# A change to a kernel

A Trainium2 kernel in Tile for eight cores. Each change is traced through the code before it is run; then its result is given, and at the end why.

## The inputs

From the reference program:

~~~python
D_MODEL = 1024
BATCH = 1
SEQ = 256
DEPTH = 2
GRID_W = 64
CTX_LEN = 256
N_MIXERS = 2
D_FF = 4 * D_MODEL
CONV_WIDTH = 31
CONV_DIM = D_MODEL
MLSTM_INNER = 2 * D_MODEL
MLSTM_HEADS = 4
MLSTM_HEAD_DIM = MLSTM_INNER // MLSTM_HEADS
QKV_CONV_WIDTH = 5
CHUNK = 128
N_A = (DEPTH + 1) // 2
N_B = DEPTH // 2
ALPHA = (2 * DEPTH) ** 0.25
BETA = (8 * DEPTH) ** -0.25
LN_EPS = 1e-5
kernel_name = 'hybrid_conformer_mlstm_dit_block'
_drawn_inputs = setup_float32
def setup_float32(seed: int = 0) -> dict:
    key = jax.random.key(0)
    ks = iter(jax.random.split(key, 48))
    def nrm(shape, scale):
        return jax.random.normal(next(ks), shape, jnp.float32) * scale
    D, E, H = D_MODEL, MLSTM_INNER, MLSTM_HEADS
    i_bias = nrm((N_B, 2, H), 0.1)
    f_bias = jnp.linspace(3.0, 6.0, H)[None, None, :] + nrm((N_B, 2, H), 0.1)
    b_gate = jnp.concatenate([i_bias[:, 0], f_bias[:, 0], i_bias[:, 1], f_bias[:, 1]], axis=-1)
    return {
        'x': nrm((BATCH, SEQ, D), 1.0),
        'c': nrm((BATCH, D), 1.0),
        'ctx': nrm((BATCH, CTX_LEN, D), 1.0),
        'c_ctx': nrm((D,), 1.0),
        'ada_w': nrm((DEPTH, D, 6 * D), 0.5 * D ** -0.5),
        'ada_b': nrm((DEPTH, 6 * D), 0.02),
        'ln1_g': 1.0 + nrm((DEPTH, D), 0.05),
        'ln1_b': nrm((DEPTH, D), 0.02),
        'ln2_g': 1.0 + nrm((DEPTH, D), 0.05),
        'ln2_b': nrm((DEPTH, D), 0.02),
        'mlp_w1': nrm((DEPTH, D, D_FF), D ** -0.5),
        'mlp_w2': nrm((DEPTH, D_FF, D), BETA * D_FF ** -0.5),
        'conv_w_pw1': nrm((N_A, D, 2 * CONV_DIM), D ** -0.5),
        'conv_b_pw1': nrm((N_A, 2 * CONV_DIM), 0.02),
        'conv_w_dw': nrm((N_A, CONV_WIDTH, CONV_DIM), CONV_WIDTH ** -0.5),
        'conv_b_dw': nrm((N_A, CONV_DIM), 0.02),
        'conv_ln_g': 1.0 + nrm((N_A, CONV_DIM), 0.05),
        'conv_ln_b': nrm((N_A, CONV_DIM), 0.02),
        'conv_w_pw2': nrm((N_A, CONV_DIM, D), BETA * CONV_DIM ** -0.5),
        'conv_b_pw2': nrm((N_A, D), 0.02),
        'ml_w_up': nrm((N_B, D, 2 * E), D ** -0.5),
        'ml_w_conv': nrm((N_B, QKV_CONV_WIDTH, E), QKV_CONV_WIDTH ** -0.5),
        'ml_b_conv': nrm((N_B, E), 0.02),
        'ml_w_q': nrm((N_B, E, E), E ** -0.5),
        'ml_w_k': nrm((N_B, E, E), E ** -0.5),
        'ml_w_v': nrm((N_B, E, E), E ** -0.5),
        'ml_w_gate': nrm((N_B, 3 * E, 4 * H), (3 * E) ** -0.5),
        'ml_b_gate': b_gate,
        'ml_w_o': nrm((N_B, E, 2 * E), E ** -0.5),
        'ml_b_o': nrm((N_B, 2 * E), 0.02),
        'ml_gn_g': 1.0 + nrm((N_B, E), 0.05),
        'ml_skip': 1.0 + nrm((N_B, E), 0.05),
        'ml_w_down': nrm((N_B, E, D), BETA * E ** -0.5),
    }
def setup_float32(seed=0):
    import zlib
    import numpy as np
    out = dict(_drawn_inputs(seed))
    spreads = {}
    factors = {'ada_b': 3.146,
     'conv_b_pw1': 8.0,
     'conv_b_dw': 8.0,
     'conv_ln_g': 8.0,
     'conv_ln_b': 22.548,
     'conv_b_pw2': 8.0,
     'ml_b_conv': 8.0,
     'ml_b_o': 25.839,
     'ml_gn_g': 28.757,
     'ml_skip': 27.235}
    for name, (base, spread) in spreads.items():
        noise = np.random.default_rng([zlib.crc32(name.encode()), seed]).standard_normal(out[name].shape)
        drawn = base * np.exp(spread * noise) if base else spread * noise
        out[name] = __import__('jax').numpy.asarray(drawn.astype(out[name].dtype))
    for name, factor in factors.items():
        out[name] = (out[name] * factor).astype(out[name].dtype)
    return out
def setup_inputs():
    return {k: jnp.asarray(v).astype(jnp.bfloat16) for k, v in setup_float32(0).items()}
~~~

## The kernel

This version passes the check below. Parts that the changes do not touch are left out, as marked.

~~~python
import ml_dtypes
import numpy as np
from concourse import bass, mybir
from concourse.libnrt import (
    TRN2_NUM_CORES_PER_NODE,
    PhysicalAddress,
    get_dma_mask_from_physical,
    logical_to_physical_core_id,
)
ALL = ("core_a", "core_b", "hbm")
GROUPS = [list(range(8))]
BF = mybir.dt.bfloat16
F32 = mybir.dt.float32
OP = mybir.AluOpType
AF = mybir.ActivationFunctionType
AX = mybir.AxisListType
ALPHA = 4.0 ** 0.25
EPS = 1e-5
T = 32
ADD, MUL, SUB, MAX, MIN = OP.add, OP.mult, OP.subtract, OP.max, OP.min
def input_shard_spec():
    return {
        "c": (None, ALL),
        "c_ctx": (ALL,),
        "ada_w": (None, ALL, None),
        "mlp_w1": (None, None, ALL),
        "mlp_w2": (None, ALL, None),
# ... lines 28 to 38 left out
def kernel(tc, ins, outs):
    with (
        tc.sbuf_pool(name="sb", bufs=1) as sb,
        tc.psum_pool(name="ps", bufs=8) as pp,
    ):
        Kernel(tc, ins, outs, sb, pp).run()
class Kernel:
    def __init__(self, tc, ins, outs, sb, pp):
        self.tc, self.nc, self.ins, self.outs, self.sb, self.pp = tc, tc.nc, ins, outs, sb, pp
        self.flip = 0
        self.gate = None
    def t(self, name, shape, dt=BF, tag=None, bufs=1):
        if tag is None:
            return self.sb.tile(shape, dt, name=name)
        return self.sb.tile(shape, dt, name=name, tag=tag, bufs=bufs)
    def psum(self, dt=F32):
        return self.pp.tile([128, 512 if dt == F32 else 1024], dt, name="ps")
    def load(self, out, in_, eng=None):
        ld = (eng or self.nc.sync).dma_start(out=out, in_=in_)
        if self.gate is not None:
            self.tc.add_manual_dep(
                ld.ins,
                self.gate.ins.name,
                mybir.DependencyInfo(mybir.DependencyClass.Sync, mybir.DependencyReason.DATA),
                reason="bulk load yields the DMA queues to the exchange",
            )
        return ld
    def after_send(self):
        self.gate = self.cc.last_trigger
    def evac(self, out, in_):
        self.flip ^= 1
        if self.flip:
            self.nc.scalar.copy(out=out, in_=in_)
        else:
            self.nc.vector.tensor_copy(out=out, in_=in_)
    def tt(self, out, a, b, op, eng=None):
        (eng or self.nc.vector).tensor_tensor(out=out, in0=a, in1=b, op=op)
    def send(self, out, in_, **pattern):
        sem = self.cc.sems[self.sent]
        self.sent += 1
        inc = self.cc.remote_dma_broadcast_einops(out, in_, remote_sem=sem, **pattern)
        self.cc.wait_inc(sem, inc, acquire=[out])
    def gather(self, out, in_):
        self.send(out, in_, repeat="R p f -> S p R f")
    def a2a(self, out, in_):
        self.send(out, in_, rearrange="R p S f -> S p R f")
    def run(self):
        t = self.t
        self.ar = [t(f"ar{i}", [128, 8, n], F32) for i, n in enumerate((32, 64))] * 2
        self.cr = [t(f"cr{s}", [128, 8, T]) for s in range(2)]
        ug0, ug1 = [t(f"ug0{s}", [128, 8, 256]) for s in range(2)], [t(f"ug1{s}", [128, 8, 256], tag=f"ug1{s}") for s in range(2)]
        prr = [t(f"prr{s}", [128, 8, 256]) for s in range(2)]
        self.ug = [ug0, ug1, [None, ug0[1]]]
        self.prr = [prr, [None, prr[1]], [None, prr[0]]]
        self.og = ug0[0]
        self.xmg = [t(f"xmg{s}", [128, 8, 512]) for s in range(2)]
        self.xcg = [t(f"xcg{s}", [128, 8, 512]) for s in range(2)]
        self.gr = t("gr", [128, 8, 16], F32)
        self.sr = t("sr", [128, 1024])
        self.st7r = t("st7r", [128, 8, 4], F32)
        shared = [*self.ar[0:2], *self.cr, *ug0, *ug1, *prr, *self.xmg, *self.xcg, self.gr, self.sr, self.st7r]
        self.sent = 0
        with self.tc.collective(replica_groups=GROUPS, shared_outs=[b[:] for b in shared], sems=24) as cc:
            self.cc = cc
            E = mybir.EngineType
            with self.tc.manual_schedule(engines={E.PE, E.DVE, E.Activation}):
                self.body()
    def body(self):
        nc, t, ins = self.nc, self.t, self.ins
        V, S, P, PE = nc.vector, nc.scalar, nc.gpsimd, nc.tensor
# ... lines 109 to 113 left out
        sel[0:4] = np.tile(np.eye(4), (1, 32))
# ... lines 115 to 123 left out
        self.load(cv[:, 1:2], ins["c"][0].rearrange("(p o) -> p o", o=1), S)
        awa, awb = [t("awa0", [128, 2048], tag="wd")], [t("awb0", [128, 4096], tag="wq")]
        self.load(awa[0][:], ins["ada_w"][0][:, 0:2048])
        cb = t("cb", [128, 7, 128])
        rA, rB, rC, rL = [t(f"r{n}", [128, 128]) for n in "ABCL"]
        self.load(cb[:].rearrange("p a b -> p (a b)"), ctab[:], S)
        self.load(rA[48:79], ins["conv_w_dw"][0], S)
        self.load(rA[0:48], vec(ins["ada_b"][0:1]), S)
        self.load(rA[81:82], ins["conv_b_dw"][:], S)
        sil = t("sil", [128, 2])
        S.activation(out=sil[:], in_=cv[:], func=AF.Silu)
        ident = cb[:, 0]
        self.ident = ident
        xf = [t(f"xf{s}", [128, 2, 1024], tag="k4", bufs=3) for s in range(2)]
        xsrc = (ins["ctx"][0], ins["x"][0])
        self.load(xf[0][:], xsrc[0].rearrange("(a p) d -> p a d", p=128))
        self.load(rA[79:81], ins["conv_b_pw1"][0].rearrange("(h c) -> h c", h=2)[:, bass.ds(pid * 128, 128)])
        wp1 = t("wp1", [128, 8, 2, 128], tag="wp1")
        def load_wp1(h):
            self.load(wp1[:, :, h], ins["conv_w_pw1"][0].rearrange("(k p) (h c) -> p k h c", p=128, h=2)[:, :, h, bass.ds(pid * 128, 128)])
        load_wp1(1)
        eps = t("eps", [128, 1], F32)
        V.memset(eps[:], EPS)
        self.eps = eps
        self.nh = t("nh", [128, 2], F32)
        V.memset(self.nh[:], -0.5)
        one = t("one", [128, 128])
        V.memset(one[:], 1.0)
        pA, pB, pC, pL = [t(f"p{n}", [128, 128], F32) for n in "ABCL"]
        def params(dst, src, n):
            ps = self.psum(BF)
            PE.transpose(ps[:, 0:n], src[0:n], ident[0:n, 0:n])
            V.tensor_copy(out=dst[:, 0:n], in_=ps[:, 0:n])
        av = [t(f"av{l}", [128, 48, 2], F32) for l in range(2)]
        def ada(l, m0, m1, i):
            n = (m1 - m0) * 2
            ps = self.psum()
            for m in range(m0, m1):
                PE.matmul(ps[:, 2 * (m - m0):2 * (m - m0) + 2], (awa[l][:, m * 128:(m + 1) * 128] if m < 16 else awb[l][:, (m - 16) * 128:(m - 15) * 128]), sil[:], start=True, stop=True)
            snd = t(f"as{i}", [128, n], F32)
            V.tensor_copy(out=snd[:], in_=ps[:, 0:n])
            self.gather(self.ar[i][:], snd[:])
        def ada_sum(l, m0, m1, i):
            o = av[l][:, m0:m1]
            V.tensor_reduce(out=o, in_=self.ar[i][:].rearrange("p r (m c) -> p m c r", c=2), op=ADD, axis=AX.X)
            self.tt(o, o, (pA, pB)[l][:, m0:m1].unsqueeze(2).to_broadcast([128, m1 - m0, 2]), ADD)
        def two(ap):
            return ap.unsqueeze(2).to_broadcast([128, 8, 2])
        ada(0, 0, 16, 0)
        self.after_send()
        load_wp1(0)
        self.load(xf[1][:], xsrc[1].rearrange("(a p) d -> p a d", p=128))
        self.load(awb[0][:], ins["ada_w"][0][:, 2048:6144])
        wp2 = t("wp2", [128, 8, 1024], tag="big")
        vp2 = ins["conv_w_pw2"][0].rearrange("(k p) d -> p k d", p=128)
        self.load(wp2[:, 0:4], vp2[:, 0:4])
        self.load(wp2[:, 4:8], vp2[:, 4:8])
        xo = t("xo", [128, 2, 256])
        for s in range(2):
            self.load(xo[:, s], xsrc[s][bass.ds(pid * T, T), :].rearrange("t (m f) -> (t m) f", m=4))
        for i, n in enumerate(("conv_ln_g", "conv_ln_b", "conv_b_pw2")):
            self.load(rL[8 * i:8 * i + 8], vec(ins[n][:]))
        self.load(rB[0:48], vec(ins["ada_b"][1:2]))
        g4 = t("g4", [4, 8, 256], tag="k4", bufs=3)
        for i, n in enumerate(("ln1_g", "ln1_b", "ln2_g", "ln2_b")):
            self.load(rB[48 + 16 * i:64 + 16 * i], vec(ins[n][:]))
            self.load(g4[:, 2 * i:2 * i + 2], ins[n][:, :].rearrange("l (m f) -> m l f", m=4))
        params(pA, rA, 82)
        dg = t("dg", [128, 31, 128], tag="wv")
        for j in range(31):
            w = pA[:, 48 + j:49 + j]
            if j % 3:
                V.tensor_scalar_mul(out=dg[:, j], in0=ident, scalar1=w)
            else:
                S.activation(out=dg[:, j], in_=ident, func=AF.Copy, scale=w)
        hbg = t("hbg", [128, 1], F32)
        V.tensor_scalar_mul(out=hbg[:], in0=pA[:, 80:81], scalar1=0.5)
        cf = t("cf", [128, 6, 128], F32)
        P.tensor_copy(out=cf[:], in_=cb[:, 0:6])
        self.cf = cf
        def turn(s):
            ps = [self.psum(BF) for _ in range(2)]
            for k in range(8):
                for a in range(2):
                    PE.transpose(ps[k // 4][:, (k % 4) * 256 + a * 128:(k % 4) * 256 + (a + 1) * 128], xf[s][:, a, k * 128:(k + 1) * 128], ident)
            return ps
        sc1 = t("sc1", [128, 8, 2], F32)
        def pw1(s, px):
            u = t(f"u{s}", [128, 8, 256], tag="k4", bufs=3)
            for k in range(8):
                src = px[k // 4][:, (k % 4) * 256:(k % 4 + 1) * 256]
                if k % 2:
                    S.activation(out=u[:, k], in_=src, func=AF.Identity, scale=sc1[:, k, s:s + 1], bias=av[0][:, k, s:s + 1])
                else:
                    V.tensor_scalar(out=u[:, k], in0=src, scalar1=sc1[:, k, s:s + 1], scalar2=av[0][:, k, s:s + 1], op0=MUL, op1=ADD)
            pg, pa = self.psum(), self.psum()
            for h, p_ in ((1, pg), (0, pa)):
                for k in range(8):
                    PE.matmul(p_[:, 0:256], wp1[:, k, h], u[:, k], start=k == 0, stop=k == 7)
                if h:
                    yield
            th = t(f"th{s}", [128, 256], tag="kh", bufs=12)
            S.activation(out=th[:], in_=pg[:, 0:256], func=AF.Tanh, scale=0.5, bias=hbg[:])
            ah = t(f"ah{s}", [128, 256], tag="kh", bufs=12)
            V.tensor_scalar(out=ah[:], in0=pa[:, 0:256], scalar1=pA[:, 79:80], scalar2=0.5, op0=ADD, op1=MUL)
            glu = t(f"glu{s}", [128, 256], tag="kh", bufs=12)
            V.scalar_tensor_tensor(out=glu[:], in0=th[:], scalar=1.0, in1=ah[:], op0=ADD, op1=MUL)
            return glu
        def conv(s, glu):
            rows, L = (1, 256) if s == 0 else (4, 64)
            pc = self.psum()
            ov = pc[:, 0:256].rearrange("p (r l) -> p r l", l=L)
            iv = glu[:].rearrange("p (r l) -> p r l", l=L)
            order = [15] + [j for j in range(31) if j != 15]
            for n_, j in enumerate(order):
                d = j - 15
                a, b = max(0, -d), L - max(0, d)
                PE.matmul(ov[:, :, a:b], dg[:, j], iv[:, :, a + d:b + d], start=n_ == 0, stop=n_ == 30)
                if n_ % 10 == 9:
                    yield
            c_ = t(f"cs{s}", [128, 8, T], tag="kh", bufs=12)
            S.activation(out=c_[:].rearrange("p r t -> p (r t)"), in_=pc[:, 0:256], func=AF.Identity, bias=pA[:, 81:82])
            self.a2a(self.cr[s][:], c_[:])
            self.after_send()
        px0 = turn(0)
        ada_sum(0, 0, 16, 0)
        V.tensor_scalar_add(out=sc1[:], in0=av[0][:, 8:16], scalar1=1.0)
        glu = self.run_gen(pw1(0, px0))
        self.drain(conv(0, glu))
        px1 = turn(1)
        w1, w2 = [], []
        def load_w1(l):
            w1.append(t(f"w1{l}", [128, 8, 512], tag="w1"))
            self.load(w1[l][:], ins["mlp_w1"][l].rearrange("(k p) f -> p k f", p=128))
        def load_w2(l):
            w2.append(t(f"w2{l}", [128, 4, 1024], tag="w2"))
            self.load(w2[l][:], ins["mlp_w2"][l].rearrange("(k p) f -> p k f", p=128))
        load_w1(0)
        def glu1():
            self.glu1 = yield from pw1(1, px1)
        q1 = glu1()
        self.drain(q1, 1)
        gt = t("gt", [128, 8, 256])
        self.gt = gt
        def late_params():
            params(pB, rB, 112)
            for i in range(4):
                ps = self.psum()
                PE.matmul(ps[:], cb[0:4, 6], g4[:, 2 * i:2 * i + 2].rearrange("p a b -> p (a b)"), start=True, stop=True)
                S.copy(out=gt[:, 2 * i:2 * i + 2].rearrange("p a b -> p (a b)"), in_=ps[:])
        sc2 = t("sc2", [128, 8, 2], F32)
        G2, B2, G3, B3, G4, B4 = [t(n, [128, 8, 2], F32) for n in ("G2", "B2", "G3", "B3", "G4", "B4")]
        lnp = lambda base, l: pB[:, base + 8 * l:base + 8 * l + 8]
        g1, b1, g2, b2 = 48, 64, 80, 96
        def fold(G, B, gam, bet, sc, sh):
            V.tensor_scalar_add(out=sc2[:], in0=sc, scalar1=1.0)
            self.tt(G[:], sc2[:], two(gam), MUL)
            self.tt(B[:], sc2[:], two(bet), MUL)
            self.tt(B[:], B[:], sh, ADD)
        gb = t("gb", [128, 8, 2], F32)
        u2, hl = [None, None], [None, None]
        def lnc(s):
            ps = self.psum(BF)
            for i in range(2):
                PE.transpose(ps[:, i * 128:(i + 1) * 128], self.cr[s][:, 4 * i:4 * i + 4].rearrange("p a t -> p (a t)"), ident)
            st = self.stat(f"c{s}")
            hb = t(f"hc{s}", [128, 256], tag="kh", bufs=12)
            V.tensor_scalar(out=hb[:], in0=ps[:, 0:256], scalar1=1.0, scalar2=0.0, op0=MUL, op1=ADD, accum_out=st[:, 0:1])
            sq = t(f"sq{s}", [128, 256], tag="kh", bufs=12)
            S.activation(out=sq[:], in_=ps[:, 0:256], func=AF.Square, accum_out=st[:, 1:2])
            yield
            self.rstd(st, cf[:, 5])
            hn = t(f"hnc{s}", [128, 256], tag="kh", bufs=12)
            V.tensor_scalar(out=hn[:], in0=hb[:], scalar1=st[:, 4:5], scalar2=st[:, 5:6], op0=MUL, op1=ADD)
            yield
            ps = self.psum(BF)
            for i in range(2):
                PE.transpose(ps[:, i * 128:(i + 1) * 128], hn[:, i * 128:(i + 1) * 128], ident)
            f = t(f"fc{s}", [128, 8, T], F32, tag="k1", bufs=8)
            kb = lambda ap: ap.unsqueeze(2).to_broadcast([128, 8, T])
            self.tt(f[:], ps[:, 0:256].rearrange("p (k t) -> p k t", t=T), kb(pL[:, 0:8]), MUL)
            self.tt(f[:], f[:], kb(pL[:, 8:16]), ADD)
            sa = t(f"sa{s}", [128, 8, T], tag="kh", bufs=12)
            S.activation(out=sa[:], in_=f[:], func=AF.Silu)
            yield
            ps = self.psum()
            for m in range(8):
                for k in range(8):
                    PE.matmul(ps[:, m * T:(m + 1) * T], wp2[:, k, m * 128:(m + 1) * 128], sa[:, k], start=k == 0, stop=k == 7)
            if s == 0:
                ada_sum(0, 16, 48, 1)
                self.tt(gb[:], av[0][:, 16:24], two(pL[:, 16:24]), MUL)
            f = t(f"fy{s}", [128, 8, T], F32, tag="k1", bufs=8)
            yb = t(f"yb{s}", [128, 2, T, 4], tag="kh", bufs=12)
            self.tt(f[:], ps[:, 0:256].rearrange("p (k t) -> p k t", t=T), kb(av[0][:, 16:24, s]), MUL)
            self.tt(yb[:].rearrange("p h t m -> p m h t"), f[:].rearrange("p (m h) t -> p m h t", h=2), kb(gb[:, :, s]).rearrange("p (m h) t -> p m h t", h=2), ADD)
            if s == 0:
                fold(G2, B2, lnp(g1, 0), lnp(b1, 0), av[0][:, 32:40], av[0][:, 24:32])
            yield
            ps = self.psum(BF)
            for i in range(2):
                PE.transpose(ps[:, i * 128:(i + 1) * 128], yb[:, i].rearrange("p t m -> p (t m)"), ident)
            hl[s] = yield from self.block(f"a{s}", xo[:, s], ps, G2[:, :, s], B2[:, :, s], self.ug[0][s], 0)
        c0 = lnc(0)
        self.drain(c0, 1)
        self.drain(q1)
        params(pL, rL, 24)
        ada(0, 16, 48, 1)
        self.drain(c0, 1)
        c1 = conv(1, self.glu1)
        self.drain(c1, 1)
        self.drain(c0, 1)
        self.drain(c1, 1)
        late_params()
        self.drain(c0, 1)
        self.drain(c1)
        load_w2(0)
        self.drain(c0, 2)
        c1 = lnc(1)
        self.drain(c1, 1)
        self.drain(c0, 1)
        self.drain(c1, 3)
        self.drain(c0, 1)
        self.drain(c1)
        awa.append(t("awa1", [128, 2048], tag="wd"))
        self.load(awa[1][:], ins["ada_w"][1][:, 0:2048])
        self.load(rC[0:10], ins["ml_w_conv"][0].rearrange("t (j p) -> (t j) p", p=128))
        self.load(rC[10:12], vec(ins["ml_b_conv"][:]))
        wup = t("wup", [128, 8, 2, 256])
        for h in range(2):
            self.load(wup[:, :, h], ins["ml_w_up"][0].rearrange("(k p) (h c) -> p k h c", p=128, h=2)[:, :, h, bass.ds(pid * 256, 256)])
        wv, wk = [t(f"w{n}", [128, 16, 256], tag=f"w{n}") for n in "vk"]
        self.load(wv[:], ins["ml_w_v"][0].rearrange("(k p) c -> p k c", p=128))
        self.drain(self.mlp("m00", self.ug[0][0], w1[0], w2[0], self.prr[0][0], av[0][:, 40:48, 0]))
        self.after_send()
        awb.append(t("awb1", [128, 4096], tag="wq"))
        self.load(awb[1][:], ins["ada_w"][1][:, 2048:6144])
        ada(1, 0, 16, 2)
        ada_sum(1, 0, 16, 2)
        fold(G3, B3, lnp(g2, 0), lnp(b2, 0), av[1][:, 8:16], av[1][:, 0:8])
        params(pC, rC, 12)
        dm = t("dm", [128, 2, 5, 128], tag="dm")
        for j in range(2):
            for a in range(5):
                V.tensor_scalar_mul(out=dm[:, j, a], in0=ident, scalar1=pC[:, a * 2 + j:a * 2 + j + 1])
        def lnb(s):
            ps = yield from self.fold_in(self.prr[0][s])
            hl[s] = yield from self.block(f"b{s}", hl[s][:], ps, G3[:, :, s], B3[:, :, s], self.ug[1][s], 2, keep=s == 1)
        xco = []
        def up(s):
            ps = self.psum()
            for j in range(2):
                for k in range(8):
                    PE.matmul(ps[:, j * 256:(j + 1) * 256], wup[:, k, 0, j * 128:(j + 1) * 128], self.ug[1][s][:, :, k * T:(k + 1) * T], start=k == 0, stop=k == 7)
            xm = t(f"xm{s}", [128, 512])
            for j in range(2):
                self.evac(xm[:, j * 256:(j + 1) * 256], ps[:, j * 256:(j + 1) * 256])
            self.gather(self.xmg[s][:], xm[:])
            pc = self.psum()
            for j in range(2):
                for n_, a in enumerate((2, 0, 1, 3, 4)):
                    d = a - 2
                    lo, hi = max(0, -d), 256 - max(0, d)
                    PE.matmul(pc[:, j * 256 + lo:j * 256 + hi], dm[:, j, a], xm[:, j * 256 + lo + d:j * 256 + hi + d], start=n_ == 0, stop=n_ == 4)
            xc = t(f"xc{s}", [128, 512])
            for j in range(2):
                S.activation(out=xc[:, j * 256:(j + 1) * 256], in_=pc[:, j * 256:(j + 1) * 256], func=AF.Silu, bias=pC[:, 10 + j:11 + j])
            xco.append(xc)
            self.gather(self.xcg[s][:], xc[:])
        m1, l0 = self.mlp("m01", self.ug[0][1], w1[0], w2[0], self.prr[0][1], av[0][:, 40:48, 1]), lnb(0)
        self.drain(m1, 3)
        self.weave(l0, m1)
        self.after_send()
        self.load(wk[:], ins["ml_w_k"][0].rearrange("(k p) c -> p k c", p=128))
        up(0)
        l1 = lnb(1)
        kq = t("kq", [128, 2, 2, 512], tag="ug10")
        vT = t("vT", [128, 2, 512], tag="k2", bufs=4)
        kT, qT = kq[:, 0], kq[:, 1]
        def project(w, src, dst, s):
            ps = self.psum()
            for j in range(2):
                for kk in range(16):
                    PE.matmul(ps[:, j * 256:(j + 1) * 256], w[:, kk, j * 128:(j + 1) * 128], src[s][:, kk // 2, (kk % 2) * 256:(kk % 2) * 256 + 256], start=kk == 0, stop=kk == 15)
                    if kk % 8 == 7 and kk + j < 16:
                        yield
            self.evac(dst[:, :, s * 256:(s + 1) * 256], ps[:].rearrange("p (j t) -> p j t", j=2))
        v0 = project(wv, self.xmg, vT, 0)
        self.drain(l1, 1)
        self.drain(v0, 1)
        self.drain(l1, 1)
        self.weave(v0, l1)
        up(1)
        ha2 = hl[1]
        self.after_send()
        ada(1, 16, 48, 3)
        wq = t("wq", [128, 16, 256], tag="wq")
        self.load(wq[:], ins["ml_w_q"][0].rearrange("(k p) c -> p k c", p=128))
        wg = t("wg", [128, 3, 2, 16])
        for i in range(3):
# ... lines 424 to 444 left out
        ps = self.psum()
# ... lines 446 to 449 left out
        S.activation(out=sz[:], in_=ps[:], func=AF.Silu)
# ... lines 451 to 454 left out
        for dst, src in ((zt, sz), (xt, xco[1])):
# ... lines 456 to 470 left out
        ps = self.psum(BF)
# ... lines 472 to 477 left out
        V.tensor_scalar_mul(out=bg8[:], in0=bg[:], scalar1=0.125)
        ps = self.psum()
# ... lines 480 to 504 left out
        def out_gate():
            for tau in range(2):
                PE.matmul(po[tau][:], one[0:1, :], bo[:], start=True, stop=False)
                for kk in range(16):
                    PE.matmul(po[tau][:], self.xmg[1][:, kk // 2, (kk % 2) * 256 + tau * 128:(kk % 2) * 256 + (tau + 1) * 128], wo[:, kk].rearrange("p d c -> p (d c)"), start=False, stop=kk == 15)
                    if kk % 4 == 3:
                        yield
        y = self.attention(cb, ident, one, pm, Vx, sS, po, out_gate(), mb, Am, Bz)
        self.drain(self.reduce_out(lambda p_, m, k: PE.matmul(p_, wd[:, k, m * 128:(m + 1) * 128], y[:, k], start=k == 0, stop=k == 1), "dn", self.prr[1][1], av[1][:, 16:24, 1]))
        ps = self.run_gen(self.fold_in(self.prr[1][1]))
        h3 = self.run_gen(self.block("d1", ha2[:], ps, G4[:, :, 1], B4[:, :, 1], self.ug[2][1], 1))
        self.drain(self.mlp("m11", self.ug[2][1], w1[1], w2[1], self.prr[2][1], av[1][:, 40:48, 1]))
        ps = self.run_gen(self.fold_in(self.prr[2][1]))
# ... lines 518 to 521 left out
    def drain(self, gen, n=1000):
        for _ in range(n):
            try:
                next(gen)
            except StopIteration:
                return
    def run_gen(self, gen):
        while True:
            try:
                next(gen)
            except StopIteration as stop:
                return stop.value
    def weave(self, *gens):
        gens = list(gens)
        while gens:
            for g in list(gens):
                try:
                    next(g)
                except StopIteration:
                    gens.remove(g)
    def stat(self, name):
        return self.t(f"st_{name}", [128, 12], F32, tag="st", bufs=4)
    def rstd(self, st, blk):
        nc = self.nc
        V = nc.vector
        ps = self.psum()
        nc.tensor.matmul(ps[:, 0:2], blk, st[:, 0:2], start=True, stop=True)
        r, nm, nv, v = [st[:, i:i + 1] for i in (4, 5, 6, 7)]
        V.tensor_scalar(out=nv, in0=ps[:, 0:1], scalar1=ps[:, 0:1], scalar2=ps[:, 1:2], op0=MUL, op1=SUB)
        V.scalar_tensor_tensor(out=v, in0=nv, scalar=0.0, in1=self.eps[:], op0=MIN, op1=SUB, reverse1=True)
        nc.gpsimd.tensor_tensor(out=r, in0=v, in1=self.nh[:, 0:1], op=OP.pow)
        V.tensor_scalar(out=nm, in0=ps[:, 0:1], scalar1=r, scalar2=-1.0, op0=MUL, op1=MUL)
    def block(self, name, base, ps, G, B, ug, gi, keep=True):
        nc, t = self.nc, self.t
        V, S, P, PE = nc.vector, nc.scalar, nc.gpsimd, nc.tensor
        l, gi = (gi % 2, gi) if gi < 2 else (gi - 2, gi)
        gam, bet = (self.gt[:, l], self.gt[:, 2 + l]) if gi < 2 else (self.gt[:, 4 + l], self.gt[:, 6 + l])
        h = t(f"h_{name}", [128, 256], F32, tag="k1", bufs=8)
        st = self.stat(name)
        V.scalar_tensor_tensor(out=h[:], in0=base, scalar=ALPHA, in1=ps[:, 0:256], op0=MUL, op1=ADD, accum_out=st[:, 0:1])
        sq = t(f"q_{name}", [128, 256], tag="kh", bufs=12)
        S.activation(out=sq[:], in_=h[:], func=AF.Square, accum_out=st[:, 1:2])
        yield
        self.rstd(st, self.cf[:, 4])
        r, nm = st[:, 4:5], st[:, 5:6]
        if ug is None:
            hf = t(f"hf_{name}", [128, 256], F32, tag="k1", bufs=8)
            V.tensor_scalar(out=hf[:], in0=h[:], scalar1=r, scalar2=nm, op0=MUL, op1=ADD)
            self.tt(hf[:], hf[:], gam, MUL)
            ob = t(f"ob_{name}", [128, 256])
            self.tt(ob[:], hf[:], bet, ADD)
            self.gather(self.og[:], ob[:])
            return None
        hn = t(f"hn_{name}", [128, 256], tag="kh", bufs=12)
        V.tensor_scalar(out=hn[:], in0=h[:], scalar1=r, scalar2=nm, op0=MUL, op1=ADD)
        yield
        pt = self.psum(BF)
        for i in range(2):
            PE.transpose(pt[:, i * 128:(i + 1) * 128], hn[:, i * 128:(i + 1) * 128], self.ident)
        u = t(f"u_{name}", [128, 8, T], tag="u", bufs=3)
        f = t(f"uf_{name}", [128, 8, T], F32, tag="k1", bufs=8)
        kv = lambda ap: ap.unsqueeze(2).to_broadcast([128, 8, T]).rearrange("p (m h) t -> p m h t", h=2)
        fv = f[:].rearrange("p (m h) t -> p m h t", h=2)
        self.tt(fv, pt[:, 0:256].rearrange("p (h t m) -> p m h t", h=2, m=4), kv(G), MUL)
        self.tt(u[:].rearrange("p (m h) t -> p m h t", h=2), fv, kv(B), ADD)
        self.gather(ug[:], u[:].rearrange("p k t -> p (k t)"))
        self.after_send()
        if not keep:
            return None
        yield
        hl = t(f"hl_{name}", [128, 256], F32, tag="ha", bufs=3)
        S.activation(out=hl[:], in_=h[:], func=AF.Identity, scale=r, bias=nm)
        P.tensor_tensor(out=hl[:], in0=hl[:], in1=gam, op=MUL)
        P.tensor_tensor(out=hl[:], in0=hl[:], in1=bet, op=ADD)
        return hl
    def mlp(self, name, ug, w1, w2, prr, gate):
        nc, t = self.nc, self.t
        hid = t(f"hid_{name}", [128, 4, 256], tag="k2", bufs=4)
        for f in range(4):
            if f % 2 == 0:
                ps = self.psum()
            p_ = ps[:, (f % 2) * 256:(f % 2) * 256 + 256]
            for k in range(8):
                nc.tensor.matmul(p_, w1[:, k, f * 128:(f + 1) * 128], ug[:, :, k * T:(k + 1) * T], start=k == 0, stop=k == 7)
            rl = t(f"rl_{name}{f}", [128, 256], tag="kh", bufs=12)
            nc.scalar.activation(out=rl[:], in_=p_, func=AF.Relu)
            self.tt(hid[:, f], rl[:], rl[:], MUL)
            yield
        yield from self.reduce_out(lambda p_, m, k: nc.tensor.matmul(p_, w2[:, k, m * 128:(m + 1) * 128], hid[:, k], start=k == 0, stop=k == 3), name, prr, gate, 4)
    def reduce_out(self, mm, name, prr, gate, nk=2):
        prs = self.t(f"prs_{name}", [128, 8, 2, T, 4], tag="k4", bufs=3)
        for mp in range(4):
            ps = self.psum()
            for c in range(2):
                m = mp * 2 + c
                for k in range(nk):
                    mm(ps[:, c * 256:(c + 1) * 256], m, k)
                dst, src = prs[:, :, m % 2, :, m // 2], ps[:, c * 256:(c + 1) * 256].rearrange("p (r t) -> p r t", t=T)
                if c:
                    self.nc.scalar.activation(out=dst, in_=src, func=AF.Copy, scale=gate[:, m:m + 1])
                else:
                    self.nc.vector.tensor_scalar_mul(out=dst, in0=src, scalar1=gate[:, m:m + 1])
            if mp < 3:
                yield
        self.a2a(prr[:], prs[:].rearrange("p r h t m -> p r (h t m)"))
    def fold_in(self, prr):
        ps = self.psum()
        for i in range(2):
            for r in range(8):
                self.nc.tensor.matmul(ps[:, i * 128:(i + 1) * 128], prr[:, r, i * 128:(i + 1) * 128], self.ident, start=r == 0, stop=r == 7)
        return ps
        yield
    def pair_send(self, dst, src):
        tc, cc = self.tc, self.cc
        sem = cc.sems[self.sent]
        self.sent += 1
        inc = None
        for arm in tc.SwitchCoreId([mybir.EngineType.Pool], n=TRN2_NUM_CORES_PER_NODE):
            me = arm.logical % 8
            peer = arm.logical - me + (me ^ 1)
# ... lines 642 to 646 left out
            inc = n
            cc.remote_dma(dst[:], src[:], remote_sem=sem, pid=pa.pnc, routing_id=pa.rid, dma_engine_mask=mask)
        cc.wait_inc(sem, inc, acquire=[dst[:]])
    def attention(self, cb, ident, one, pm, Vx, sS, po, og, mb, Am, Bz):
        nc, t = self.nc, self.t
        V, S, P, PE = nc.vector, nc.scalar, nc.gpsimd, nc.tensor
# ... lines 653 to 661 left out
        G = t("G", [128, 4, 4], F32)
        V.tensor_reduce(out=G[:].rearrange("p a b -> p (a b)"), in_=self.gr[:].rearrange("p r f -> p f r"), op=ADD, axis=AX.X)
# ... lines 664 to 667 left out
        V.scalar_tensor_tensor(out=ab[:], in0=gf, scalar=-1.0, in1=gf, op0=MUL, op1=MIN)
        S.activation(out=ab[:], in_=ab[:], func=AF.Exp)
        S.activation(out=ab[:], in_=ab[:], func=AF.Ln, bias=1.0)
        V.scalar_tensor_tensor(out=lf[:], in0=gf, scalar=0.0, in1=ab[:], op0=MIN, op1=SUB)
        ex = t("ex", [128, 4, 2], F32)
        V.memset(ex[:], 0.0)
        V.tensor_copy(out=ex[:, 1, 0:1], in_=lf[:, 0, 0:1])
        V.tensor_copy(out=ex[:, 0, 1:2], in_=lf[:, 1, 1:2])
        self.tt(ex[:, 2], lf[:, 0], lf[:, 1], ADD)
        self.tt(ex[:, 3, 0:1], ex[:, 2, 0:1], lf[:, 2, 0:1], ADD)
        V.tensor_copy(out=ex[:, 3, 1:2], in_=ex[:, 2, 1:2])
# ... lines 679 to 686 left out
        V.tensor_copy(out=Fc[:].rearrange("p a b -> p (a b)"), in_=pf[:, 0:8])
# ... lines 688 to 690 left out
        V.tensor_scalar_add(out=Bs[:], in0=Bc[:], scalar1=float(np.log(512.0 ** -0.5)))
        lsc = t("lsc", [128, 1], F32)
        V.memset(lsc[:], float(np.log(512.0 ** -0.5)))
        self.drain(og, 1)
        mx = t("mx", [128, 2, 512], F32, tag="wp1")
        Sb = t("Sb", [128, 1024], tag="k2", bufs=4)
        pb = []
        for d in range(2):
            p_ = self.psum()
            for i, tau in enumerate((0, 1, 2, 3) if d == 0 else (1, 0, 3, 2)):
                PE.matmul(p_[:, i * 128:(i + 1) * 128], Bc[:, d, tau:tau + 1].to_broadcast([128, 128]), idf if d == 0 else jf, start=True, stop=True)
            V.tensor_tensor_scan(out=mx[:, d], data0=p_[:], data1=zer[:].to_broadcast([128, 512]), initial=0.0, op0=MAX, op1=MAX)
            if d == 0:
                for half in range(2):
                    self.tt(Sb[:, half * 512:(half + 1) * 512], sS[:, half * 512:(half + 1) * 512], self.sr[:, half * 512:(half + 1) * 512], ADD)
        Mx = [mx[:, 0, 256:512], mx[:, 1, 511:255:-1]]
        self.drain(og, 1)
        Ws, e4 = [], []
        m4 = t("m4", [128, 2, 2], F32)
        for d in range(2):
            pt_ = [t(f"P{d}{i}", [128, 2, 256], tag="k1", bufs=8) for i in range(2)]
            W = t(f"W{d}", [128, 4, 256], tag="k2", bufs=4)
            M = Mx[d]
# ... lines 714 to 719 left out
            for kap in (0, 1):
                S.activation(out=pt_[0][:, kap], in_=M, func=AF.Exp, scale=-1.0, bias=Bs[:, d, kap:kap + 1])
            for kap in (2, 3):
                q0 = (kap - 2) * 128
                S.activation(out=pt_[1][:, kap - 2, q0:q0 + 128], in_=dia[kap][:], func=AF.Exp, scale=-1.0, bias=lsc[:])
            kf, q0 = (2, 128) if d == 0 else (3, 0)
            S.activation(out=pt_[1][:, kf - 2, q0:q0 + 128], in_=M[:, q0:q0 + 128], func=AF.Exp, scale=-1.0, bias=Bs[:, d, kf:kf + 1])
            self.tt(W[:, 0:2].rearrange("p a b -> p (a b)"), Sb[:, 0:512], pt_[0][:].rearrange("p a b -> p (a b)"), MUL)
            self.tt(W[:, kf], Sb[:, kf * 256:(kf + 1) * 256], pt_[1][:, kf - 2], MUL)
            ko = 5 - kf
            qo = (ko - 2) * 128
            self.tt(W[:, ko, qo:qo + 128], Sb[:, ko * 256 + qo:ko * 256 + qo + 128], pt_[1][:, ko - 2, qo:qo + 128], MUL)
            Ws.append(W)
            if d:
                mrow = t("mrow", [1, 256], F32, tag="k1", bufs=8)
                V.tensor_copy(out=mrow[:], in_=mx[0:1, 1, 511:255:-1])
            pm4 = self.psum()
            for tau in range(2):
                row = mx[0:1, 0, 256 + tau * 128:384 + tau * 128] if d == 0 else mrow[:, tau * 128:(tau + 1) * 128]
                PE.matmul(pm4[:, tau:tau + 1], row, onef[0:1, 0:1], start=True, stop=True)
            self.tt(m4[:, d], pm4[:, 0:2], Fc[:, d, 2:4], ADD)
            self.drain(og, 1)
        self.drain(og)
        S.activation(out=m4[:], in_=m4[:], func=AF.Exp, scale=-1.0, bias=ln2[:])
        S.preload_act_table_set("exp_and_others")
        ot = t("ot", [128, 2, 512], tag="dm")
        for tau in range(2):
            S.activation(out=ot[:, tau], in_=po[tau][:], func=AF.Tanh, scale=0.5)
            V.tensor_scalar_add(out=ot[:, tau], in0=ot[:, tau], scalar1=1.0)
        den = t("den", [128, 2, 2], F32)
        hp = [t(f"hp{tau}", [128, 2, 256], tag="k1", bufs=8) for tau in range(2)]
        hs = t("hs", [128, 2, 256], tag="k1", bufs=8)
        s7c = t("s7c", [128, 2, 2], F32)
        for d in range(2):
            nums = []
            for tau in range(2):
                ks = [0, 1, 2, 3] if tau == 1 - d else [0, 1, 2 + tau]
                ps = self.psum()
                for i, kap in enumerate(ks):
                    PE.matmul(ps[:, 0:257], Ws[d][:, kap, tau * 128:(tau + 1) * 128], Vx[:, kap, 0:257], start=i == 0, stop=i == len(ks) - 1)
                nums.append(ps)
                V.tensor_scalar(out=den[:, d, tau:tau + 1], in0=ps[:, 256:257], scalar1=-1.0, scalar2=ps[:, 256:257], op0=MUL, op1=MAX)
            self.tt(den[:, d], den[:, d], m4[:, d], MAX)
            V.reciprocal(out=den[:, d], in_=den[:, d])
            for tau in range(2):
                S.activation(out=hp[tau][:, d], in_=nums[tau][:, 0:256], func=AF.Copy, scale=den[:, d, tau:tau + 1])
                self.tt(hp[tau][:, d], hp[tau][:, d], ot[:, tau, d * 256:(d + 1) * 256], MUL)
        sq = t("hsq", [128, 256], tag="kh", bufs=12)
        for tau in range(2):
            V.scalar_tensor_tensor(out=hs[:, tau], in0=hp[tau][:, 0], scalar=1.0, in1=hp[tau][:, 1], op0=MUL, op1=ADD, accum_out=s7c[:, 0, tau:tau + 1])
            S.activation(out=sq[:], in_=hs[:, tau], func=AF.Square, accum_out=s7c[:, 1, tau:tau + 1])
        s7 = t("s7", [128, 8, 4], F32)
        self.tt(s7[:], s7c[:].rearrange("p a b -> p (a b)").unsqueeze(1).to_broadcast([128, 8, 4]), pm[:].unsqueeze(2).to_broadcast([128, 8, 4]), MUL)
        self.a2a(self.st7r[:], s7[:])
        tot = t("tot", [128, 4], F32)
        V.tensor_reduce(out=tot[:], in_=self.st7r[:].rearrange("p r f -> p f r"), op=ADD, axis=AX.X)
        V.tensor_scalar_mul(out=tot[:], in0=tot[:], scalar1=1.0 / 512)
# ... lines 777 to 781 left out
        V.scalar_tensor_tensor(out=m2[:], in0=m2[:], scalar=0.0, in1=self.eps[:].to_broadcast([128, 2]), op0=MIN, op1=SUB, reverse1=True)
        P.tensor_tensor(out=rr[:, 0:2], in0=m2[:], in1=self.nh[:], op=OP.pow)
        V.scalar_tensor_tensor(out=rr[:, 2:4], in0=mu, scalar=-1.0, in1=rr[:, 0:2], op0=MUL, op1=MUL)
        y1 = t("y1", [128, 2, 256], tag="k1", bufs=8)
        y = t("y", [128, 2, 256], tag="k1", bufs=8)
        ps = self.psum(BF)
# ... lines 788 to 796 left out
        V.tensor_copy(out=y[:].rearrange("p j t -> p (j t)"), in_=ps[:, 0:512])
        return y
~~~

## The check

Each version is built for the chip and then run in the instruction-level simulator with its race detector on. The run must end, and the outputs must be finite and agree with the reference within bounds. A version can fail by a data race, a semaphore race, a deadlock, NaN or inf, wrong values, a read of memory that it has not written, or a refusal by the build. The simulator fills memory that was never written with NaN and refuses most reads of bytes that still belong to an earlier tile. Tile gives a tile its slot at its first write; tiles of one tag take their slots in the order in which the code first writes them, while other ready work may be reordered; a deadlock over slots is found when the kernel is built.

## Change 1, to the kernel above

~~~diff
--- before.py
+++ after.py
@@ -58,13 +58,13 @@
         if self.gate is not None:
             self.tc.add_manual_dep(
                 ld.ins,
-                self.gate.ins.name,
+                self.gate.name,
                 mybir.DependencyInfo(mybir.DependencyClass.Sync, mybir.DependencyReason.DATA),
                 reason="bulk load yields the DMA queues to the exchange",
             )
         return ld
     def after_send(self):
-        self.gate = self.cc.last_trigger
+        self.gate = self.last_src
     def evac(self, out, in_):
         self.flip ^= 1
         if self.flip:
@@ -74,6 +74,8 @@
     def tt(self, out, a, b, op, eng=None):
         (eng or self.nc.vector).tensor_tensor(out=out, in0=a, in1=b, op=op)
     def send(self, out, in_, **pattern):
+        E = mybir.EngineType
+        self.last_src = next(i for i in reversed(self.nc.cur_bb.bb.instructions) if i.engine in (E.DVE, E.Activation))
         sem = self.cc.sems[self.sent]
         self.sent += 1
         inc = self.cc.remote_dma_broadcast_einops(out, in_, remote_sem=sem, **pattern)
@@ -141,7 +143,6 @@
         wp1 = t("wp1", [128, 8, 2, 128], tag="wp1")
         def load_wp1(h):
             self.load(wp1[:, :, h], ins["conv_w_pw1"][0].rearrange("(k p) (h c) -> p k h c", p=128, h=2)[:, :, h, bass.ds(pid * 128, 128)])
-        load_wp1(1)
         eps = t("eps", [128, 1], F32)
         V.memset(eps[:], EPS)
         self.eps = eps
@@ -171,6 +172,7 @@
             return ap.unsqueeze(2).to_broadcast([128, 8, 2])
         ada(0, 0, 16, 0)
         self.after_send()
+        load_wp1(1)
         load_wp1(0)
         self.load(xf[1][:], xsrc[1].rearrange("(a p) d -> p a d", p=128))
         self.load(awb[0][:], ins["ada_w"][0][:, 2048:6144])
@@ -190,12 +192,16 @@
             self.load(g4[:, 2 * i:2 * i + 2], ins[n][:, :].rearrange("l (m f) -> m l f", m=4))
         params(pA, rA, 82)
         dg = t("dg", [128, 31, 128], tag="wv")
-        for j in range(31):
-            w = pA[:, 48 + j:49 + j]
-            if j % 3:
-                V.tensor_scalar_mul(out=dg[:, j], in0=ident, scalar1=w)
-            else:
-                S.activation(out=dg[:, j], in_=ident, func=AF.Copy, scale=w)
+        order = [15] + [j for j in range(31) if j != 15]
+        def build_dg(n0, n1):
+            for n_ in range(n0, n1):
+                j = order[n_]
+                w = pA[:, 48 + j:49 + j]
+                if n_ % 3:
+                    V.tensor_scalar_mul(out=dg[:, j], in0=ident, scalar1=w)
+                else:
+                    S.activation(out=dg[:, j], in_=ident, func=AF.Copy, scale=w)
+        build_dg(0, 12)
         hbg = t("hbg", [128, 1], F32)
         V.tensor_scalar_mul(out=hbg[:], in0=pA[:, 80:81], scalar1=0.5)
         cf = t("cf", [128, 6, 128], F32)
@@ -216,12 +222,17 @@
                     S.activation(out=u[:, k], in_=src, func=AF.Identity, scale=sc1[:, k, s:s + 1], bias=av[0][:, k, s:s + 1])
                 else:
                     V.tensor_scalar(out=u[:, k], in0=src, scalar1=sc1[:, k, s:s + 1], scalar2=av[0][:, k, s:s + 1], op0=MUL, op1=ADD)
+            yield
+            if s == 0:
+                build_dg(12, 22)
             pg, pa = self.psum(), self.psum()
             for h, p_ in ((1, pg), (0, pa)):
                 for k in range(8):
                     PE.matmul(p_[:, 0:256], wp1[:, k, h], u[:, k], start=k == 0, stop=k == 7)
                 if h:
                     yield
+            if s == 0:
+                build_dg(22, 31)
             th = t(f"th{s}", [128, 256], tag="kh", bufs=12)
             S.activation(out=th[:], in_=pg[:, 0:256], func=AF.Tanh, scale=0.5, bias=hbg[:])
             ah = t(f"ah{s}", [128, 256], tag="kh", bufs=12)
@@ -234,7 +245,6 @@
             pc = self.psum()
             ov = pc[:, 0:256].rearrange("p (r l) -> p r l", l=L)
             iv = glu[:].rearrange("p (r l) -> p r l", l=L)
-            order = [15] + [j for j in range(31) if j != 15]
             for n_, j in enumerate(order):
                 d = j - 15
                 a, b = max(0, -d), L - max(0, d)
@@ -249,8 +259,14 @@
         ada_sum(0, 0, 16, 0)
         V.tensor_scalar_add(out=sc1[:], in0=av[0][:, 8:16], scalar1=1.0)
         glu = self.run_gen(pw1(0, px0))
-        self.drain(conv(0, glu))
+        k0 = conv(0, glu)
+        self.drain(k0, 1)
         px1 = turn(1)
+        def glu1():
+            self.glu1 = yield from pw1(1, px1)
+        q1 = glu1()
+        self.drain(q1, 1)
+        self.drain(k0)
         w1, w2 = [], []
         def load_w1(l):
             w1.append(t(f"w1{l}", [128, 8, 512], tag="w1"))
@@ -259,14 +275,10 @@
             w2.append(t(f"w2{l}", [128, 4, 1024], tag="w2"))
             self.load(w2[l][:], ins["mlp_w2"][l].rearrange("(k p) f -> p k f", p=128))
         load_w1(0)
-        def glu1():
-            self.glu1 = yield from pw1(1, px1)
-        q1 = glu1()
         self.drain(q1, 1)
         gt = t("gt", [128, 8, 256])
         self.gt = gt
         def late_params():
-            params(pB, rB, 112)
             for i in range(4):
                 ps = self.psum()
                 PE.matmul(ps[:], cb[0:4, 6], g4[:, 2 * i:2 * i + 2].rearrange("p a b -> p (a b)"), start=True, stop=True)
@@ -328,13 +340,13 @@
         self.drain(c0, 1)
         self.drain(q1)
         params(pL, rL, 24)
+        self.drain(c0, 1)
         ada(0, 16, 48, 1)
-        self.drain(c0, 1)
         c1 = conv(1, self.glu1)
         self.drain(c1, 1)
         self.drain(c0, 1)
         self.drain(c1, 1)
-        late_params()
+        params(pB, rB, 112)
         self.drain(c0, 1)
         self.drain(c1)
         load_w2(0)
@@ -342,30 +354,42 @@
         c1 = lnc(1)
         self.drain(c1, 1)
         self.drain(c0, 1)
-        self.drain(c1, 3)
-        self.drain(c0, 1)
-        self.drain(c1)
         awa.append(t("awa1", [128, 2048], tag="wd"))
         self.load(awa[1][:], ins["ada_w"][1][:, 0:2048])
         self.load(rC[0:10], ins["ml_w_conv"][0].rearrange("t (j p) -> (t j) p", p=128))
         self.load(rC[10:12], vec(ins["ml_b_conv"][:]))
+        self.drain(c1, 2)
+        self.drain(c0, 1)
+        self.drain(c1, 1)
+        late_params()
+        m0 = self.mlp("m00", self.ug[0][0], w1[0], w2[0], self.prr[0][0], av[0][:, 40:48, 0])
+        self.drain(m0, 1)
+        self.drain(c1, 1)
+        self.drain(m0, 1)
+        self.drain(c1, 1)
+        self.drain(m0, 2)
+        self.drain(c1, 1)
+        self.drain(m0, 1)
+        self.drain(c1)
         wup = t("wup", [128, 8, 2, 256])
         for h in range(2):
             self.load(wup[:, :, h], ins["ml_w_up"][0].rearrange("(k p) (h c) -> p k h c", p=128, h=2)[:, :, h, bass.ds(pid * 256, 256)])
         wv, wk = [t(f"w{n}", [128, 16, 256], tag=f"w{n}") for n in "vk"]
         self.load(wv[:], ins["ml_w_v"][0].rearrange("(k p) c -> p k c", p=128))
-        self.drain(self.mlp("m00", self.ug[0][0], w1[0], w2[0], self.prr[0][0], av[0][:, 40:48, 0]))
-        self.after_send()
-        awb.append(t("awb1", [128, 4096], tag="wq"))
-        self.load(awb[1][:], ins["ada_w"][1][:, 2048:6144])
         ada(1, 0, 16, 2)
-        ada_sum(1, 0, 16, 2)
-        fold(G3, B3, lnp(g2, 0), lnp(b2, 0), av[1][:, 8:16], av[1][:, 0:8])
         params(pC, rC, 12)
         dm = t("dm", [128, 2, 5, 128], tag="dm")
         for j in range(2):
             for a in range(5):
-                V.tensor_scalar_mul(out=dm[:, j, a], in0=ident, scalar1=pC[:, a * 2 + j:a * 2 + j + 1])
+                w = pC[:, a * 2 + j:a * 2 + j + 1]
+                if a % 2:
+                    V.tensor_scalar_mul(out=dm[:, j, a], in0=ident, scalar1=w)
+                else:
+                    S.activation(out=dm[:, j, a], in_=ident, func=AF.Copy, scale=w)
+        self.drain(m0)
+        self.after_send()
+        awb.append(t("awb1", [128, 4096], tag="wq"))
+        self.load(awb[1][:], ins["ada_w"][1][:, 2048:6144])
         def lnb(s):
             ps = yield from self.fold_in(self.prr[0][s])
             hl[s] = yield from self.block(f"b{s}", hl[s][:], ps, G3[:, :, s], B3[:, :, s], self.ug[1][s], 2, keep=s == 1)
@@ -391,8 +415,17 @@
             xco.append(xc)
             self.gather(self.xcg[s][:], xc[:])
         m1, l0 = self.mlp("m01", self.ug[0][1], w1[0], w2[0], self.prr[0][1], av[0][:, 40:48, 1]), lnb(0)
-        self.drain(m1, 3)
-        self.weave(l0, m1)
+        self.drain(m1, 1)
+        ada_sum(1, 0, 16, 2)
+        fold(G3, B3, lnp(g2, 0), lnp(b2, 0), av[1][:, 8:16], av[1][:, 0:8])
+        self.drain(m1, 2)
+        self.drain(l0, 1)
+        self.drain(m1, 1)
+        self.drain(l0, 1)
+        self.drain(m1, 2)
+        self.drain(l0, 1)
+        self.drain(m1)
+        self.drain(l0)
         self.after_send()
         self.load(wk[:], ins["ml_w_k"][0].rearrange("(k p) c -> p k c", p=128))
         up(0)
@@ -598,9 +631,7 @@
         nc, t = self.nc, self.t
         hid = t(f"hid_{name}", [128, 4, 256], tag="k2", bufs=4)
         for f in range(4):
-            if f % 2 == 0:
-                ps = self.psum()
-            p_ = ps[:, (f % 2) * 256:(f % 2) * 256 + 256]
+            p_ = self.psum()[:, 0:256]
             for k in range(8):
                 nc.tensor.matmul(p_, w1[:, k, f * 128:(f + 1) * 128], ug[:, :, k * T:(k + 1) * T], start=k == 0, stop=k == 7)
             rl = t(f"rl_{name}{f}", [128, 256], tag="kh", bufs=12)
@@ -611,12 +642,12 @@
     def reduce_out(self, mm, name, prr, gate, nk=2):
         prs = self.t(f"prs_{name}", [128, 8, 2, T, 4], tag="k4", bufs=3)
         for mp in range(4):
-            ps = self.psum()
             for c in range(2):
                 m = mp * 2 + c
+                ps = self.psum()
                 for k in range(nk):
-                    mm(ps[:, c * 256:(c + 1) * 256], m, k)
-                dst, src = prs[:, :, m % 2, :, m // 2], ps[:, c * 256:(c + 1) * 256].rearrange("p (r t) -> p r t", t=T)
+                    mm(ps[:, 0:256], m, k)
+                dst, src = prs[:, :, m % 2, :, m // 2], ps[:, 0:256].rearrange("p (r t) -> p r t", t=T)
                 if c:
                     self.nc.scalar.activation(out=dst, in_=src, func=AF.Copy, scale=gate[:, m:m + 1])
                 else:
@@ -730,6 +761,9 @@
             qo = (ko - 2) * 128
             self.tt(W[:, ko, qo:qo + 128], Sb[:, ko * 256 + qo:ko * 256 + qo + 128], pt_[1][:, ko - 2, qo:qo + 128], MUL)
             Ws.append(W)
+            self.drain(og, 1)
+        self.drain(og)
+        for d in range(2):
             if d:
                 mrow = t("mrow", [1, 256], F32, tag="k1", bufs=8)
                 V.tensor_copy(out=mrow[:], in_=mx[0:1, 1, 511:255:-1])
@@ -738,8 +772,6 @@
                 row = mx[0:1, 0, 256 + tau * 128:384 + tau * 128] if d == 0 else mrow[:, tau * 128:(tau + 1) * 128]
                 PE.matmul(pm4[:, tau:tau + 1], row, onef[0:1, 0:1], start=True, stop=True)
             self.tt(m4[:, d], pm4[:, 0:2], Fc[:, d, 2:4], ADD)
-            self.drain(og, 1)
-        self.drain(og)
         S.activation(out=m4[:], in_=m4[:], func=AF.Exp, scale=-1.0, bias=ln2[:])
         S.preload_act_table_set("exp_and_others")
         ot = t("ot", [128, 2, 512], tag="dm")
~~~

### Trace

1. Hunks in the diff's order.
   - `load`, `after_send`, `send`: loads are gated on the latest DVE or Activation instruction before a send (`self.last_src`), no longer on the trigger.
   - `load_wp1(1)` moves behind the first send and becomes gated.
   - `dg` (tag "wv", 31 slices) is built in three parts, in `order`.
   - `pw1` gains a yield after `u` and calls `build_dg`; `order` leaves `conv`.
   - `conv(0)` becomes `k0`, interleaved with `turn(1)` and `q1`.
   - `params(pB, rB, 112)` leaves `late_params` and takes its old place; `late_params` (writes `gt`, reads `g4`) moves later.
   - `ada(0, 16, 48, 1)` moves after one step of `c0`.
   - `mlp("m00")` interleaves with `c1`; `ada_sum(1, ...)` and the G3/B3 fold move into the m01 stretch; half of `dm` goes to Activation.
   - `mlp` and `reduce_out` take one PSUM tile per 256 columns.
   - `attention`: the `pm4` matmuls move into a second loop after `og` is drained.

2. Gate. In `ada`, `V.tensor_copy(out=snd[:], ...)` precedes `self.gather`, so the reversed search returns that copy. `send` sets `last_src` before any `after_send()` runs, and the first `load` calls still see `self.gate` as None. Does the dependency go forward? The gate instruction is traced before the load that names it, so the edge points forward. A DMA issued on the scalar queue may also match `E.Activation`, but for the first gate the newest match is the DVE copy. Closed by `self.last_src = next(i for i in reversed(...))` sitting at the top of `send`.

3. `wp1`. Both halves are now loaded after `ada(0, 0, 16, 0)`. The first reader is `PE.matmul(p_[:, 0:256], wp1[:, k, h], ...)` in `pw1(0)`, traced later. The order is write, then read.

4. `dg`. `build_dg(0, 12)` covers `order[0]` = 15, `order[1]` = 0, through `order[11]` = 10. `build_dg(12, 22)` covers 11 to 14, then 16 to 21; the last call covers 22 to 30. All 31 are covered. `self.run_gen(pw1(0, px0))` runs both inner calls before `k0` is created, and `pA` columns 48 to 78 come from `params(pA, rA, 82)` earlier. `ident` times a [128,1] scalar is the old operand form on both engines. Every slice is written before `conv` reads it.

5. `k0` and `q1`, PSUM. `drain(k0, 1)` reaches the yield at `n_ == 9` with `pc` open; `turn(1)` opens two tiles; `q1` writes `u1` and stops at the new yield. Three tiles are live, under eight. `u1` uses "k4" with three slots: xf0, xf1, g4, u0, u1 in order. u0 follows xf0's release after `turn(0)`; for u1, xf1 is finished by `turn(1)`, traced before it. `q1` then takes one step to `pg` and finishes in `drain(q1)`. No cycle appears.

6. `pB`. Does the fold for G2 find it? Yields of `lnc`: 1 after `sq`, 2 after `hn`, 3 after `sa`, 4 after `yb` and `fold(G2, ...)`. Then come `block`'s yields: 5 after `sq`, 6 after `hn`, 7 after the send (with `keep`), and then the tail. Calls on `c0`: one (to 1), one (to 2) before `ada(0, 16, 48, 1)`, one (to 3), then `params(pB, rB, 112)`, then one (to 4). The fold comes after the write, and `ada_sum(0, 16, 48, 1)` comes after its send. Fine.

7. `gt`. Does `late_params` still precede every reader? Continue counting `c0`: `self.drain(c0, 2)` takes it to 6. After `c1 = lnc(1); self.drain(c1, 1)`, `self.drain(c0, 1)` takes it to 7, just past `self.gather(ug[:], ...)` and `self.after_send()`. Seven calls in all: 1+1+1+1+2+1.
   Then come the awa1 and rC loads, `self.drain(c1, 2)`, and `self.drain(c0, 1)`. This eighth call resumes after yield 7 and runs the tail of `block("a0", ...)`:
   `S.activation(out=hl[:], in_=h[:], ...)`
   `P.tensor_tensor(out=hl[:], in0=hl[:], in1=gam, op=MUL)`
   `P.tensor_tensor(out=hl[:], in0=hl[:], in1=bet, op=ADD)`
   With `gi` = 0, `gam` is `self.gt[:, 0]` and `bet` is `self.gt[:, 2]`. Only after this, and one more step of `c1`, is `late_params()` called.

8. Who else could write `gt`? It is created by `gt = t("gt", [128, 8, 256])` after `load_w1(0)`, with its own tag and one slot. Its only printed writer is `S.copy(out=gt[:, 2 * i:2 * i + 2]...)` in `late_params`. Everything between that creation and the eighth call on `c0` is printed, so no left-out line intervenes. Is the tail skipped by `keep`? The call in `lnc` passes no `keep`, so it is True and the tail runs. In the old text `late_params()` stood before the fourth step of `c0`; now it stands after the eighth.
   Could scheduling save it? Dependencies follow tracing order, so the later `S.copy` is a write after that read, never its producer. The Pool instructions read `gt` when it has no slot and no data. This holds on every schedule.

9. Remaining places. `late_params` still precedes `prs_m00`, so `g4` is read before that "k4" tile needs a slot. In `mlp`, each 256-column group starts its own bank with `start=k == 0`, which the PSUM page of the Trainium skill allows: the opening matmul clears the bits of its bank, and no other group shares that bank.

10. Stage two. `self.ar[2]` is `self.ar[0]`; its reader `ada_sum(0, 0, 16, 0)` is traced long before `ada(1, 0, 16, 2)`. `awa1` reuses "wd" after awa0's only matmuls, in `ada(0, 0, 16, 0)`. `awb1` reuses "wq" after `ada(0, 16, 48, 1)`. G3 and B3 are folded before `l0` takes its first step, and `pB` is complete by then.

11. `attention`. `out_gate` yields eight times; the drains inside the first loop and `self.drain(og)` finish `po` before `ot` reads it. `mrow` still gets `mx[0:1, 1, ...]` before its matmul, and `m4` is complete before its `Exp`. Lines 714 to 719 are left out and do not bear on the finding.

12. Weighing. The fault of steps 7 and 8 is certain: `hl` for context block a0 multiplies by an unwritten `gt`. If the run gets that far, NaN in `hl[0]` is a later effect; the read itself comes first. A build complaint about a tile with no slot is the nearest alternative form. Forecast: failure by a read of memory never written.

Verdict before the run: it reads memory that it has not written, or goes out of bounds (chance of passing: 3 in 100).

### Result

The version read memory that it had not written, or went out of bounds.

~~~text
concourse.bass_interp.WorkerFailure: Worker process crashed during simulation: 1 (exit code 1), 2 (exit code 1), 3 (exit code 1), 5 (exit code 1), 7 (exit code 1)
Worker 1 raised RuntimeError: Attempt to read data for sbuf tensor gt_372 (id: 59) accessed memory that's uninitialized
(The other workers' errors are in this exception's `raised`, and on stderr.)
~~~

## Trying a fix

Steps 7 and 8 found it. The message's `gt_372` is the tile `gt`, read uninitialized; worker 1 is one of five crashed workers listed. The eighth `c0` step must follow `late_params()`, so the call moves directly before it, after `self.drain(c1, 2)`.

~~~diff
--- before.py
+++ after.py
@@ -360,7 +360,7 @@
         self.load(rC[10:12], vec(ins["ml_b_conv"][:]))
         self.drain(c1, 2)
+        late_params()
         self.drain(c0, 1)
         self.drain(c1, 1)
-        late_params()
         m0 = self.mlp("m00", self.ug[0][0], w1[0], w2[0], self.prr[0][0], av[0][:, 40:48, 0])
         self.drain(m0, 1)
~~~

All four copies into `gt` now precede both Pool reads in the tail of block a0, and the tail of a1 comes later still. `g4` is still read before `prs_m00` takes its k4 slot. The four PSUM tiles of `late_params` are each released by their own copy while `c1` rests after `sa` with none open. What remains is a second fault behind the crash, in the new gates or the interleaved exchanges; none shows in the printed lines. Chance of passing: 87 in 100.

The patched version passed the check.

The pass confirms that tracing `late_params()` before the eighth step of `c0` suffices, and that no second fault behind the crash stopped this check; the patched version was not run on a chip. The patch cures the fault. It keeps the rest of the change and gives up only part of the delay of `late_params()`, by one step each of `c0` and `c1`. No run tested a single hunk alone.

## Why change 1 failed

Tile's tracking of dependencies and the stated check decide the case: a read depends on the writes traced before it, and this read of the unwritten `gt` is refused. Before the change, `late_params()` stood ahead of the fourth step of `c0`, well before the tail. A chip (not run) would take whatever bytes lie in `gt`: `hl[0]`, the base of `lnb(0)`, would be wrong and would reach `self.ug[1][0]`.

The trace in hindsight. The forecast was right, by the real cause. Steps 6 to 8 decided it by counting the yields of `lnc` and `block` against the drains of `c0`.

Step 7 is false in one count: "Seven calls in all: 1+1+1+1+2+1". Those are six calls making seven steps, so "This eighth call" is the seventh call and the eighth step. Step 8 repeats the slip in "the eighth call on `c0`". Step 1 is also off in "half of `dm` goes to Activation": the test `a % 2` sends six of the ten slices there. The conclusion is unchanged.

The first result settles the doubt in step 12: the build did not complain about the tile, and the simulator refused the read before any NaN was reported. Step 8's "has no slot" is not shown by the run, which reports only uninitialized data. The pass of the patched version, which moves nothing but `late_params()`, bears the cause out.

To carry over. When a change moves a parameter writer among drained generators, count the yields of each generator and the steps of each drain, and check that the writer is traced before the step that emits the first reader, including a tail after the last yield.
